# A change to a kernel

A Trainium2 kernel in Tile. Each change is traced through the code before it is run; then its result is given, and at the end why.

## The inputs

From the reference program:

~~~python
D_MODEL = 1024
BATCH = 1
SEQ = 512
DEPTH = 1
PLE_DIM = 256
D_RG = D_MODEL // 2
RG_BLOCKS = 8
RG_BLOCK = D_RG // RG_BLOCKS
CONV_WIDTH = 4
RG_C = 8.0
D_HG = D_MODEL // 2
HG_HEAD_DIM = 128
HG_HEADS = D_HG // HG_HEAD_DIM
HG_CHUNK = 64
D_MIX = D_RG + D_HG
D_IN = 2 * D_RG + 4 * D_HG
EPS = 1e-6
DEPTH_2 = 4
CTX_LEN = 256
GRID_W = 64
N_MIXERS = 3
N_CONV_LAYERS = (DEPTH_2 + 2) // N_MIXERS
N_RWKV_LAYERS = (DEPTH_2 + 1) // N_MIXERS
N_ATTN_LAYERS = DEPTH_2 // N_MIXERS
CONV_WIDTH_2 = 31
RWKV_HEAD = 64
RWKV_HEADS = D_MODEL // RWKV_HEAD
DECAY_LORA = 64
ICLR_LORA = 64
ATTN_HEAD = 128
ATTN_Q_HEADS = D_MODEL // 64
ATTN_KV_HEADS = ATTN_Q_HEADS // 2
ATTN_GROUP = ATTN_Q_HEADS // ATTN_KV_HEADS
ATTN_QW = ATTN_Q_HEADS * ATTN_HEAD
ATTN_KVW = ATTN_KV_HEADS * ATTN_HEAD
Q_BLOCK = 128
ROPE_THETA = 10000.0
AXIS_DIM = ATTN_HEAD // 2
NORM_EPS = 1e-6
LN_EPS = 1e-5
GN_EPS = 64e-5
_drawn_inputs = setup_inputs
def setup_inputs(seed=0):
    out = dict(first_inputs(seed))
    for name, value in second_inputs(seed + 1).items():
        if name != "x":
            out[name + "_2"] = value
    return out
def setup_inputs(seed=0):
    import zlib
    import numpy as np
    out = dict(_drawn_inputs(seed))
    spreads = {}
    factors = {'conv_b': 2.735,
     'rg_ba': 8.0,
     'rg_bx': 6.442,
     'hg_lb': 8.0,
     'ple_norm_w': 2.824,
     'b_ple_gate': 2.79,
     'norm_g_2': 2.88,
     'conv_db_2': 4.808,
     'conv_ln_g_2': 5.447,
     'conv_ln_b_2': 6.332,
     'rwkv_w1_2': 8.0,
     'rwkv_w2_2': 8.0,
     'rwkv_a0_2': 3.354,
     'rwkv_a1_2': 2.955,
     'rwkv_a2_2': 2.873,
     'rwkv_ln_g_2': 8.0,
     'rwkv_ln_b_2': 8.0,
     'attn_q_g_2': 8.0,
     'attn_k_g_2': 8.0,
     'final_g_2': 2.864}
    for name, (base, spread) in spreads.items():
        noise = np.random.default_rng([zlib.crc32(name.encode()), seed]).standard_normal(out[name].shape)
        drawn = base * np.exp(spread * noise) if base else spread * noise
        out[name] = jnp.asarray(drawn.astype(out[name].dtype))
    for name, factor in factors.items():
        out[name] = (out[name] * factor).astype(out[name].dtype)
    return out
~~~

## The kernel

This version passes the check below. Parts that the changes do not touch are left out, as marked.

~~~python
import math
from contextlib import ExitStack
import numpy as np
import concourse.bass as bass
import concourse.tile as tile
from concourse import mybir
from concourse._compat import with_exitstack
F32 = mybir.dt.float32
F32R = mybir.dt.float32r
AF = mybir.ActivationFunctionType
ALU = mybir.AluOpType
AX = mybir.AxisListType
PSUM = bass.MemoryType.PSUM
DRAM = bass.MemoryType.DRAM
P = 128
D = 1024
T = 512
TC = 256
TA = T + TC
KT = D // P
TILES = [0, 128, 256, 384]
EPS = 1e-6
T3=0
WPRIO = 200
CPRIO = 800
FB=[int(c) for c in "2221122333"]
RB=2
LB=8
BA=[int(c) for c in "0100"]
NE=2
DQ=lambda nc,i: {"s":nc.sync,"a":nc.scalar,"p":nc.gpsimd}["ssss"[i]]
WB=3
AP=[int(c) for c in "11"]
LT=2
MS=9
CB=4
CK=256
HP1=60
# ... lines 39 to 45 stand in the diff
    ("hg_lb", 8), ("hg_norm_w", 1), ("ple_norm_w", 8), ("norm_g_2", 32), ("c_2", 8), ("c_ctx_2", 8),
    ("mod_b_2", 96), ("conv_db_2", 16), ("conv_ln_g_2", 16), ("conv_ln_b_2", 16), ("conv_dw_2", 496),
    ("rwkv_mu_2", 48), ("rwkv_w0_2", 16), ("rwkv_a0_2", 16), ("rwkv_k_k_2", 8), ("rwkv_k_a_2", 8),
    ("rwkv_r_k_2", 8), ("rwkv_ln_g_2", 8), ("rwkv_ln_b_2", 8),
]
COL = {}
_n = 0
for _name, _c in VECS:
    COL[_name] = _n
    _n += _c
NCOL = _n
NGRP = (NCOL + P - 1) // P
class Ctx:
    pass
class K:
    def __init__(self, tc, ins, taps=None):
        self.tc = tc
        self.nc = tc.nc
        self.ins = ins
        self.taps = taps or {}
        self.es = ExitStack()
        self.wprio = WPRIO
    def tap(self, name, ap):
        if name in self.taps:
            self.nc.sync.dma_start(self.taps[name], ap)
    def pool(self, es, name, bufs=1, **kw):
        return es.enter_context(self.tc.tile_pool(name=name, bufs=bufs, **kw))
    def setup(self):
        nc, es = self.nc, self.es
        self.const = self.pool(es, "const")
        self.small = self.pool(es, "small", bufs=3)
        self.open_w(side="right")
        self.ident = self.const.tile([P, P], F32, name="ident")
        self.cols = self.const.tile([P, NCOL], F32, name="cols")
        self.eps6 = self.const.tile([P, 1], F32, name="eps6")
        nc.vector.memset(self.eps6, EPS)
        self.eps5 = self.const.tile([P, 1], F32, name="eps5")
        nc.vector.memset(self.eps5, 1e-5)
        self.inv_d = self.const.tile([P, P], F32, name="inv_d")
        nc.vector.memset(self.inv_d, 1.0 / D)
        self.eps12 = self.const.tile([P, 1], F32, name="eps12")
        nc.vector.memset(self.eps12, 1e-12)
        self.epsg = self.const.tile([P, 1], F32, name="epsg")
        nc.vector.memset(self.epsg, 256e-5)
        self.KC, self.KA, self.NK = KC_OFF, KC_OFF["ka"], KC_OFF["nk"]
    def open_w(self, bufs=WB, **kw):
        self.wes = ExitStack()
        self.wpool = self.pool(self.wes, "wpool", bufs=bufs, **kw)
        self.open_psum()
    def close_w(self):
        self.pes.close()
        self.wes.close()
    def open_psum(self):
        self.pes = ExitStack()
        self.pmm = self.pool(self.pes, "pmm", bufs=6, space=PSUM)
        self.ptr = self.pool(self.pes, "ptr", bufs=2, space=PSUM)
    def open_stream(self, **kw):
        self.ses = ExitStack()
        return self.pool(self.ses, "stream", **kw).tile([P, 4, D], F32, name="X")
    def open_ctx(self, **kw):
        return self.pool(self.ses, "streamc", **kw).tile([P, 2, D], F32, name="XC")
    def mm(self):
        return self.pmm.tile([P, 512], F32, name="mm")
    def close_stream(self):
        self.ses.close()
    def load_cols(self, g0, g1):
        with self.tc.tile_pool(name="colp", bufs=2) as pool:
            self._load_cols(pool, g0, g1)
    def _load_cols(self, pool, g0, g1):
        nc = self.nc
        for g in range(g0, g1):
            r0, r1 = g * P, min(NCOL, (g + 1) * P)
            rows = pool.tile([P, P], F32, name="rows")
            for name, cnt in VECS:
                a, b = max(COL[name], r0), min(COL[name] + cnt, r1)
                if a >= b:
                    continue
                src = self.ins[name]
                nd = len(src.shape)
                if nd > 1:
# ... lines 126 to 134 left out
    def split_w(self, raw, n, eng="act"):
# ... lines 136 to 142 left out
        nc.vector.tensor_tensor(lo[:, :n], raw, hi[:, :n].bitcast(F32), ALU.subtract)
# ... lines 144 to 199 left out
    def normed_T(self, X, gain, pool):
# ... lines 201 to 203 left out
        with self.tc.tile_pool(name="ntw", bufs=1) as work:
# ... lines 205 to 210 left out
            for k in range(KT):
# ... lines 212 to 216 left out
                nc.vector.scalar_tensor_tensor(lo[:, k, :], ps, g, hi[:, k, :].bitcast(F32), ALU.mult, ALU.subtract)
        return hi, lo
    def split_x(self, hi, lo, x, act=False):
# ... lines 220 to 224 left out
        nc.vector.tensor_tensor(lo, x, hi.bitcast(F32), ALU.subtract)
    def first_block(self, X):
        nc, ins = self.nc, self.ins
        with ExitStack() as es:
            big = self.pool(es, "fb")
            mix = big.tile([P, KT, T], F32, name="mix")
            with ExitStack() as es2:
# ... lines 232 to 256 left out
                ab, e, z, z2, acc, c4, c4n = [up.tile([P, 4], F32, name=f"sp{i}") for i in range(7)]
# ... lines 258 to 264 left out
                nc.vector.tensor_scalar(acc, z2, 1.0 / 17.0, 1.0 / 15.0, ALU.mult, ALU.add)
                for q in (13, 11, 9, 7, 5, 3, 1):
                    nc.vector.tensor_tensor(acc, acc, z2, ALU.mult)
                    nc.vector.tensor_scalar(acc, acc, 1.0 / q, None, ALU.add)
                nc.vector.tensor_tensor(acc, acc, z, ALU.mult)
                nc.vector.tensor_scalar(ab, ab, 0.0, None, ALU.max)
                nc.vector.scalar_tensor_tensor(acc, acc, 2.0, ab, ALU.mult, ALU.add)
                nc.vector.tensor_scalar(c4, acc, -4.0, None, ALU.mult)
                nc.vector.tensor_scalar(c4n, acc, 4.0, None, ALU.mult)
# ... lines 274 to 314 left out
                nc.vector.tensor_tensor(e0, l0, m, ALU.subtract)
                nc.vector.tensor_tensor(e1, l1, m, ALU.subtract)
# ... lines 317 to 336 left out
                for hf in range(2):
# ... lines 338 to 375 left out
                    nc.vector.tensor_tensor(b3, blast.unsqueeze(2).to_broadcast([P, 16, 64]), b3, ALU.subtract)
# ... lines 377 to 442 left out
        with ExitStack() as es2:
# ... lines 444 to 449 left out
            for k in range(2):
# ... lines 451 to 454 left out
                nc.vector.tensor_tensor(pl[:, k, :], ps, ph[:, k, :].bitcast(F32), ALU.subtract)
# ... lines 456 to 586 left out
    def residual(self, work, gate, x, t, ns, ps):
        nc = self.nc
        tmp = work.tile([P, 512], F32, name="restmp", bufs=2)
        nc.vector.tensor_tensor(tmp, ps, gate[:, ns], ALU.mult)
        nc.vector.tensor_tensor(x[:, t, ns], x[:, t, ns], tmp, ALU.add)
    def conv_layer(self, i, X, XC):
# ... lines 593 to 606 left out
        with ExitStack() as es:
            es2 = es.enter_context(ExitStack())
            hp = self.pool(es2, "cvh", side="right")
            hh, hl = self.hT_split(segs, gs, sh, hp)
            yp = self.pool(es, "cv")
            sg = yp.tile([P, KT, W], F32, name="sg")
            cv = yp.tile([P, KT, W], F32, name="cvo")
            warm = yp.tile([P, 1], F32, name="warm")
            dwh = yp.tile([P, 32, KT], F32, name="dwh")
            nc.vector.memset(dwh[:, 31, :], 0.0)
            nc.vector.tensor_scalar(dwh.rearrange("p a b -> p (a b)")[:, 0:31 * KT], self.col("conv_dw_2", 248 * j, 248), 0.5, None, ALU.mult)
            dwq = yp.tile([P, 4, 8, KT], F32, name="dwq")
            ps = self.ptr.tile([P, 512], F32, name="tr")
            for g in range(4):
                for q in range(4):
                    nc.tensor.matmul(ps[32 * q:32 * q + 32, 64 * g:64 * g + 64], self.ident[:, 32 * g:32 * g + 32],
                                     dwh[:, q::4, :], start=True, stop=True)
            nc.scalar.activation(dwq.rearrange("p g m k -> p (g m k)"), ps[:, 0:256], AF.Copy)
            id32 = yp.tile([P, 32], F32, name="id32")
            nc.vector.tensor_reduce(id32, self.ident.rearrange("p (g c) -> p c g", g=4), axis=AX.X, op=ALU.add)
            shift = yp.tile([P, W], F32, name="shift")
            sel = yp.tile([P, 2, P], F32, name="lnsel")
            for i in range(2):
                nc.vector.tensor_tensor(sel[:, i, :], self.ident[:, 32 * i:32 * i + 1].to_broadcast([P, P]),
                                        self.ident[:, 64 + 32 * i:65 + 32 * i].to_broadcast([P, P]), ALU.add)
            if ns == 2:
                nc.gpsimd.memset(sg[:, :, 256:272], 0.0)
                nc.gpsimd.memset(shift[:, 256:272], 0.0)
                nc.gpsimd.memset(cv[:, :, 256:272], 0.0)
            sums = [self.mm()]
            if ns == 2:
                sums.insert(0, self.ptr.tile([P, 512], F32, name="tr"))
            for ps in sums:
                nc.tensor.matmul(ps[:, 0:1], self.inv_d, self.inv_d[:, 0:1], start=True, stop=True)
            with es2:
                xh, xl = (lambda k: hh[:, k, :]), (lambda k: hl[:, k, :])
                work = self.pool(es2, "cvw", bufs=2)
                def proj(sec, kt):
                    ps = [self.mm() for _ in range(ns)]
                    self.linear_fm([ps[q][:, :lens[q]] for q in range(ns)], w_in, sec * D + kt * P, xh, xl, spans)
                    return ps
                def gate(kt):
                    ps = proj(2, kt)
                    for q in range(ns):
                        nc.scalar.activation(sg[:, kt, offs[q]:offs[q] + lens[q]], ps[q][:, :lens[q]], AF.Silu)
                def gated(kt):
                    pb, pa = proj(1, kt), proj(0, kt)
                    yp_ = work.tile([P, W + 32], F32, name="ypad", bufs=3)
                    nc.gpsimd.memset(yp_[:, 0:15], 0.0)
                    if ns == 2:
                        nc.gpsimd.memset(yp_[:, 271:287], 0.0)
                    nc.gpsimd.memset(yp_[:, W + 15:W + 32], 0.0)
                    with self.tc.high_priority(offset=CPRIO):
                        for q in range(ns):
                            y = yp_[:, 15 + offs[q]:15 + offs[q] + lens[q]]
                            nc.scalar.activation(y, pb[q][:, :lens[q]], AF.Tanh, scale=0.5)
                            nc.vector.scalar_tensor_tensor(y, y, 1.0, pa[q][:, :lens[q]], ALU.add, ALU.mult)
                    return yp_
                def spread(kt, yp_):
                    w = work.tile([P, 8, 4, 32], F32, name="wst", bufs=1)
                    nc.vector.tensor_tensor(w, dwq[:, :, :, kt].rearrange("p g m -> p m g").unsqueeze(3).to_broadcast([P, 8, 4, 32]),
                                            id32.unsqueeze(1).unsqueeze(1).to_broadcast([P, 8, 4, 32]), ALU.mult)
                    y4 = work.tile([P, 4, W + 28], F32, name="y4", bufs=1)
                    for g in range(4):
                        for q in range(4):
                            nc.sync.dma_start(y4[32 * q:32 * q + 32, g, :], yp_[32 * g:32 * g + 32, q:q + W + 28])
                    return y4, w
                def conv_pe(kt, y4, w):
                    ps = [self.mm() for _ in range(ns)]
                    for q in range(ns):
                        for m in range(8):
                            for g in range(4):
                                nc.tensor.matmul(ps[q][32 * g:32 * g + 32, :lens[q]], w[:, m, g, :],
                                                 y4[:, g, offs[q] + 4 * m:offs[q] + 4 * m + lens[q]], start=m == 0, stop=m == 7)
                    for q in range(ns):
                        sl = slice(offs[q], offs[q] + lens[q])
                        nc.vector.scalar_tensor_tensor(cv[:, kt, sl], ps[q][:, :lens[q]], self.col("conv_db_2", 8 * j + kt),
                                                       shift[:, sl], ALU.add, ALU.subtract)
                def conv_dve(kt, yp_):
                    acc = cv[:, kt, :]
                    nc.vector.tensor_scalar(acc, yp_[:, 0:W], dwh[:, 0, kt:kt + 1], self.col("conv_db_2", 8 * j + kt),
                                            ALU.mult, ALU.add)
                    for tap in range(1, 31):
                        nc.vector.scalar_tensor_tensor(acc, yp_[:, tap:tap + W], dwh[:, tap, kt:kt + 1], acc, ALU.mult, ALU.add)
                    if kt:
                        nc.vector.tensor_tensor(acc, acc, shift, ALU.subtract)
                def shift_of(kt):
                    acc = cv[:, kt, :]
                    for q in range(ns):
                        ps, sl = self.mm(), slice(offs[q], offs[q] + lens[q])
                        nc.tensor.matmul(ps[:, :lens[q]], self.inv_d, acc[:, sl], start=True, stop=True)
                        nc.scalar.activation(shift[:, sl], ps[:, :lens[q]], AF.Copy, scale=float(KT))
                    nc.vector.tensor_tensor(acc, acc, shift, ALU.subtract)
                def sums_of(kt):
                    for q in range(ns):
                        rhs, sl = [], slice(offs[q], offs[q] + lens[q])
                        for k in (kt, kt + 1):
                            sq = work.tile([P, 512], F32, name="sq")
                            nc.scalar.activation(sq[:, :lens[q]], cv[:, k, sl], AF.Square)
                            rhs += [cv[:, k, sl], sq[:, :lens[q]]]
                        if kt == KT - 2 and ns == 1:
                            nc.scalar.activation(warm, sq[:, 0:1], AF.Sqrt)
                        for i, x in enumerate(rhs):
                            nc.tensor.matmul(sums[q][32 * i:32 * i + 32, :lens[q]], self.inv_d[:, 0:32], x,
                                             start=kt == 0, stop=kt == KT - 2)
# ... lines 712 to 725 stand in the diff
                        sums_of(kt - 3)
                gate(KT - 2)
                conv_pe(KT - 1, *ops[KT - 1])
                sums_of(KT - 2)
                gate(KT - 1)
            self.wprio = WPRIO
            with ExitStack() as es2:
                op = self.pool(es2, "cvo", side="right")
                hi = op.tile([P, KT, W], F32R, name="cy_hi")
                lo = op.tile([P, KT, W], F32R, name="cy_lo")
                es3 = es2.enter_context(ExitStack())
                work = self.pool(es3, "cvlw", bufs=2)
                mean = work.tile([P, W], F32, name="mean", bufs=1)
                rstd = work.tile([P, W], F32, name="rstd", bufs=1)
                if ns == 2:
                    nc.gpsimd.memset(mean[:, 256:272], 0.0)
                    nc.gpsimd.memset(rstd[:, 256:272], 1.0)
                ssb = work.tile([P, W], F32, name="ssb", bufs=1)
                stat = [[self.mm(), self.mm()] for _ in range(ns)]
                for q in range(ns):
                    sv = ssb[:, offs[q]:offs[q] + lens[q]]
                    nc.scalar.activation(sv, sums[q][:, :lens[q]], AF.Copy)
                    for i in range(2):
                        nc.tensor.matmul(stat[q][i][:, :lens[q]], sel[:, i, :], sv, start=True, stop=True)
                chunks = [(0, 0, CK), (0, CK, 512)] if ns == 1 else [(0, 0, 256), (1, 0, 512)]
                chunks = [(a + offs[q], b + offs[q], stat[q][0][:, a:b], stat[q][1][:, a:b]) for q, a, b in chunks]
                def norm(k, a, b, eng):
                    y = cv[:, k, a:b]
                    eng.tensor_tensor(y, y, mean[:, a:b], ALU.subtract)
                    nc.vector.tensor_tensor(y, y, rstd[:, a:b], ALU.mult)
                    nc.scalar.activation(y, y, AF.Silu, scale=self.col("conv_ln_g_2", 8 * j + k),
                                         bias=self.col("conv_ln_b_2", 8 * j + k))
                    nc.vector.tensor_tensor(y, y, sg[:, k, a:b], ALU.mult)
                    nc.scalar.activation(hi[:, k, a:b], y, AF.Copy)
                    nc.vector.tensor_tensor(lo[:, k, a:b], y, hi[:, k, a:b].bitcast(F32), ALU.subtract)
                for a, b, s1, s2 in chunks:
                    nc.scalar.activation(rstd[:, a:b], s1, AF.Square)
                for a, b, s1, s2 in chunks:
                    nc.vector.tensor_tensor(rstd[:, a:b], s2, rstd[:, a:b], ALU.subtract)
                    nc.scalar.activation(rstd[:, a:b], rstd[:, a:b], AF.Sqrt, bias=self.eps5)
                for a, b, s1, s2 in chunks:
                    nc.scalar.activation(mean[:, a:b], s1, AF.Copy)
                for c, (a, b, s1, s2) in enumerate(chunks):
                    with self.tc.high_priority(offset=HP1 if c == 0 else 0):
                        nc.vector.reciprocal(rstd[:, a:b], rstd[:, a:b])
                        norm(0, a, b, nc.gpsimd)
                for k in range(1, KT):
                    norm(k, 0, W, nc.gpsimd)
                es3.close()
                work = self.pool(es2, "cvrw", bufs=2)
                gates = [self.bcast_cols(op, f"gate{q}", lambda k, s=s: ga[:, k, s:s + 1]) for q, (x, nt, s) in enumerate(segs)]
                tiles = [(q, t) for q, (x, nt, s) in enumerate(segs) for t in range(nt)]
                for nh in range(2):
                    nsl = slice(nh * 512, (nh + 1) * 512)
                    def done(jj, t, ps, nsl=nsl):
                        q, tt = tiles[jj]
                        self.residual(work, gates[q], segs[q][0], tt, nsl, ps)
                    self.linear_tm(w_out, nh * 512, lambda k: hi[:, k, :], lambda k: lo[:, k, :],
                                   [offs[q] + t * P for q, t in tiles], done, last=1 + nh * (LG - 1))
    def final(self, X, out):
        nc = self.nc
        with ExitStack() as es:
            st = self.pool(es, "fin", bufs=2)
            fw = self.bcast_row("fg", self.ins["final_g_2"], st)
            rstd = self.rms_rstd(X, 4, st)
            ov = out.rearrange("o (t p) n -> p (o t) n", p=P)
            for i in range(4):
                nc.vector.scalar_tensor_tensor(X[:, i, :], X[:, i, :], rstd[:, i:i + 1], fw, ALU.mult, ALU.mult)
                nc.sync.dma_start(ov[:, i, :], X[:, i, :])
    def rwkv_layer(self, X, XC):
        nc, ins, tc = self.nc, self.ins, self.tc
        NP, H = 8, 16
        dh = 0.5 * math.exp(-0.5)
        gs, sh, ga = self.modulation(1)
        dram = lambda name, shape: tc.dram_tile(list(shape), F32, name=name)
        xd, xcd = dram("x_spill", (P, 4, D)), dram("xc_spill", (P, 2, D))
        k_d, rn_d = dram("k_d", (NP, P, TA)), dram("rn_d", (H, TA))
        r_d = dram("r_d", (NP, P, TA))
        f_d, ar_d = [[dram(f"{n}{d}_d", (12, P, NP, 2, 64)) for d in range(2)] for n in ("f", "ar")]
        pc_d = dram("pc_d", (2, P, NP, 12))
# ... lines 806 to 865 left out
        def lerped(n, first=False):
            his, los = [], []
            for k in range(KT):
                if first:
                    nc.gpsimd.tensor_tensor(xx[:, k, :], h[:, k, 0:WH], h[:, k, 2:WH + 2], ALU.add)
                    nc.vector.scalar_tensor_tensor(xx[:, k, :], xx[:, k, :], 0.5, h[:, k, 1:WH + 1], ALU.mult, ALU.subtract)
# ... lines 872 to 875 left out
        def low_rank():
            for nm, n, outs in (("rwkv_w1_2", 1, t1), ("rwkv_a1_2", 4, a1)):
# ... lines 878 to 899 left out
                for d in range(2):
                    nc.scalar.activation(outs[d][hs[0]], hi[hs[d]].bitcast(F32), AF.Copy)
                    nc.vector.tensor_tensor(outs[d][hs[1]], t[hs[d]], hi[hs[d]].bitcast(F32), ALU.subtract)
# ... lines 903 to 993 left out
        def features(p):
            lw = []
            for src in (w2, a2):
# ... lines 997 to 1002 left out
                nc.vector.tensor_tensor(wl, w32[hs[0]], wh[hs[0]].bitcast(F32), ALU.subtract)
# ... lines 1004 to 1331 left out
        for nh in range(2):
# ... lines 1333 to 1335 left out
            def done_v(j, t, ps, nh=nh, lnb=lnb):
# ... lines 1337 to 1345 left out
                nc.vector.tensor_tensor(vc, p3, bc(m), ALU.subtract)
# ... lines 1347 to 1380 left out
        with ExitStack() as es:
# ... lines 1382 to 1387 left out
            for t in early + late:
# ... lines 1389 to 1395 left out
                for q in range(2):
# ... lines 1397 to 1402 left out
                    nc.vector.tensor_tensor(lo[:, 4 * q:4 * q + 4, rows], p3, hv.bitcast(F32), ALU.subtract)
# ... lines 1404 to 1418 left out
    def attn_layer(self, X, XC):
# ... lines 1420 to 1426 left out
        with ExitStack() as esl:
# ... lines 1428 to 1439 left out
            def split(hi, lo, x):
                nc.gpsimd.tensor_scalar(hi, x, 1.0, 1.0, ALU.mult, ALU.mult)
                (nc.gpsimd if AP[0] else nc.vector).tensor_tensor(lo, x, hi.bitcast(F32), ALU.subtract)
# ... lines 1443 to 1554 left out
            with ExitStack() as es:
# ... lines 1556 to 1592 left out
                def probs(hd, kt):
# ... lines 1594 to 1599 left out
                    nc.vector.tensor_tensor(u.tl, pt, u.th.bitcast(F32), ALU.subtract)
                def values(hd, kt, th, tl):
# ... lines 1602 to 1607 left out
                    if kt == 5:
# ... lines 1609 to 1614 left out
                        for a, n, hi, lo in parts(hd):
                            nc.scalar.activation(hi, g4[:, a:a + n], AF.Copy)
                            (nc.gpsimd if AP[1] else nc.vector).tensor_tensor(lo, g4[:, a:a + n], hi.bitcast(F32), ALU.subtract)
# ... lines 1618 to 1638 left out
            with ExitStack() as es:
                op = self.pool(es, "ato", side="right")
                work = self.pool(es, "atow", bufs=2, side="right")
                gate = self.bcast_cols(op, "agate", lambda k: ga[:, k, 0:1])
                for nh in range(2):
                    nsl = slice(nh * 512, (nh + 1) * 512)
                    self.linear_tm(w_out, nh * 512, lambda k: Gated(k, 0), lambda k: Gated(k, 1), TILES,
                                   lambda j, t, ps, nsl=nsl: self.residual(work, gate, X, j, nsl, ps), kts=16,
# ... lines 1647 to 1763 left out
~~~

## The check

Each version is built for the chip and then run in the instruction-level simulator with its race detector on. The run must end, and the outputs must be finite and agree with the reference within bounds. A version can fail by a data race, a semaphore race, a deadlock, NaN or inf, wrong values, a read of memory that it has not written, or a refusal by the build. The simulator fills memory that was never written with NaN and refuses most reads of bytes that still belong to an earlier tile. Tile gives a tile its slot at its first write; tiles of one tag take their slots in the order in which the code first writes them, while other ready work may be reordered; a deadlock over slots is found when the kernel is built.

## Change 1, to the kernel above

~~~diff
--- before.py
+++ after.py
@@ -39,7 +39,6 @@
 LG=2
 EXP=[int(c) for c in "0001"]
 NAS=[[int(c) for c in x] for x in "00001121200000 00000101000000 00000010100000".split()]
-GL=2
 PEK=((2,4,6,7),(3,6,7))
 VECS = [
     ("norm_mix_w", 8), ("conv_w", 16), ("conv_b", 4), ("rg_ba", 4), ("rg_bx", 4), ("rg_lambda", 4),
@@ -712,14 +711,14 @@
                 on_pe, ops, self.wprio = PEK[ns - 1], {}, CPRIO
                 for kt in range(KT):
                     yp_ = gated(kt)
-                    if kt == 1:
+                    if kt == 2:
                         shift_of(0)
                     if kt in on_pe:
                         ops[kt] = spread(kt, yp_)
                     else:
                         conv_dve(kt, yp_)
-                    if kt >= GL:
-                        gate(kt - GL)
+                    if kt == 1 or kt > 2:
+                        gate(max(0, kt - 2))
                     if kt - 1 in on_pe:
                         conv_pe(kt - 1, *ops[kt - 1])
                     if kt % 2 and kt > 2:
~~~

### Trace

1. The diff, in order.
   - Hunk 1 removes the module constant `GL=2`.
   - Hunk 2a turns `if kt == 1:` into `if kt == 2:` before `shift_of(0)`. It touches the SBUF tiles `shift` and `cv[:, 0, :]`, plus one `mm` PSUM tile per segment.
   - Hunk 2b replaces `if kt >= GL: gate(kt - GL)` by `if kt == 1 or kt > 2: gate(max(0, kt - 2))`. It touches `sg[:, kt, ...]`, `ns` `mm` tiles per call, and the weights read by `proj(2, kt)`.

2. Hunk 1: does any name still use `GL`? The printed uses were `kt >= GL` and `kt - GL`, and both are gone. `LG` in `last=1 + nh * (LG - 1)` is another name, still defined as `LG=2`. Left-out lines could use `GL`, but nothing printed does. Closed as far as the printed lines go.

3. Hunk 2b: is each gate computed exactly once?
   - kt=0: none. kt=1: `gate(max(0, -1))` is `gate(0)`. kt=2: neither condition holds, so none.
   - kt=3 gives gate 1, kt=4 gives 2, kt=5 gives 3, kt=6 gives 4, kt=7 gives 5.
   - After the loop, `gate(KT - 2)` and `gate(KT - 1)` give 6 and 7.

   All of `sg[:, 0..7, :]` is written once, before `norm` reads it. Only gate 0 moves, from kt=2 to kt=1, and its operands `xh`, `xl` and `w_in` exist before the loop. Coverage closes.

4. Hunk 2b: can the `mm` tag run out? It has `bufs=6`, and `sums` holds one `mm` tile for the layer (with ns=2 the other sum is a `tr` tile), which leaves five. `gated` needs 2*ns = 4 at most, released by `AF.Tanh` and the `scalar_tensor_tensor`. `gate` needs 2, released by `AF.Silu`. `shift_of` takes one per segment, released by its `AF.Copy`. Each consumer follows its own matmuls in the code and needs no later `mm` tile, so the slots come back. No cycle.

5. Hunk 2a: who reads `shift` before kt=2? The PE sets are `PEK=((2,4,6,7),(3,6,7))`, chosen by `PEK[ns - 1]`.
   - kt=0 is in neither set: `conv_dve(0)` runs, and `if kt:` is false, so `shift` is not read.
   - kt=1 is in neither set either: `conv_dve(1, yp_)` runs. Its 31 taps write `cv[:, 1, :]`, then `if kt:` holds and `nc.vector.tensor_tensor(acc, acc, shift, ALU.subtract)` reads all W columns of `shift`.
   - kt=2: `shift_of(0)` is now emitted, and its `nc.scalar.activation(shift[:, sl], ...)` is the first write of the data columns.

   Before the change, `shift_of(0)` stood ahead of `conv_dve(1)` in the same trip.

6. Does another line fill `shift` in time? It is created by `shift = yp.tile([P, W], F32, name="shift")`. With ns=2, `nc.gpsimd.memset(shift[:, 256:272], 0.0)` fills only the 16 gap columns; columns 0:256 and 272 onward stay unwritten. With ns=1 the memset does not run at all. No other printed line writes `shift` before kt=2.

7. Could scheduling move the later write ahead of the read? The read is traced first, so the `activation` into `shift` is a write after read on the same bytes. Tile tracks that dependency and keeps the write behind the subtract. The stale read therefore occurs on every schedule, and it is ordered, so no race arises.

8. What follows at later trips? At kt=2, `shift_of(0)` reads the complete `cv[:, 0, :]`, writes `shift`, and centres channel tile 0. From then on `conv_dve` for kt>2 and `conv_pe` (first called at kt=3 with ns=1, at kt=4 with ns=2) read a written `shift`. Only `cv[:, 1, :]` is spoilt. `sums_of(0)` at kt=3 squares `cv[:, 1, sl]` and feeds it to the `inv_d` matmul, so spoilt values there would spread to the mean, `rstd` and output.

9. Which failure is met first? The unwritten bytes either hold the simulator's NaN fill or still belong to an earlier tile, whose read is refused. Both are a read of memory this version has not written, and the spoilt values of step 8 come after it. With ns=1 the read also precedes the tile's first write, which gives it its slot; whether the build objects there is not shown, so a build refusal remains a smaller possibility. How the ns=1 and ns=2 calls are ordered lies in left-out lines, but both contain the fault.

10. Weighing: the gate reordering and the removed constant look harmless. The delayed `shift_of(0)` leaves `conv_dve(1)` subtracting an unwritten `shift` for either value of ns, certain on every schedule. The forecast is a failure by a read of never-written memory, with NaN downstream as the runner-up.

Verdict before the run: it reads memory that it has not written, or goes out of bounds (chance of passing: 2 in 100).

### Result

The version read memory that it had not written, or went out of bounds.

~~~text
RuntimeError: Attempt to read data for sbuf tensor shift_3111 (id: 357) accessed memory that's potentially conflicting with
  - hT_lo_2407 (line 202, 
~~~

## Trying a fix

Step 5 found it: `shift_3111` is the tile that `conv_dve(1)` subtracts unwritten, and its bytes still belong to `hT_lo_2407`, line 202, where the message is cut. The repair must defer that subtraction until after the delayed `shift_of(0)`, keeping the delay itself.

~~~diff
--- before.py
+++ after.py
@@ -688,5 +688,5 @@
                     for tap in range(1, 31):
                         nc.vector.scalar_tensor_tensor(acc, yp_[:, tap:tap + W], dwh[:, tap, kt:kt + 1], acc, ALU.mult, ALU.add)
-                    if kt:
+                    if kt > 1:
                         nc.vector.tensor_tensor(acc, acc, shift, ALU.subtract)
                 def shift_of(kt):
@@ -714,4 +714,5 @@
                     if kt == 2:
                         shift_of(0)
+                        nc.vector.tensor_tensor(cv[:, 1, :], cv[:, 1, :], shift, ALU.subtract)
                     if kt in on_pe:
                         ops[kt] = spread(kt, yp_)
~~~

`shift` is now written before every read, and `cv[:, 1, :]` receives the same single subtraction after its taps and before `sums_of(0)` at kt=3. Tile 1 is in neither PE set, so nothing is subtracted twice. The patch adds no tile and no PSUM use. The remaining risk is a second fault in the moved gate or the shifted `mm` order, which looks small because every consumer directly follows its matmuls. Chance of passing: 93 in 100.

The patched version passed the check.

The pass confirms that the deferred subtraction ends the refused read and leaves outputs within bounds; the patched version was not run on a chip. It cures the fault and keeps both the delayed `shift_of(0)` and the early `gate(0)`. It gives up only the subtraction of tile 1 at kt=1, which now waits until kt=2. Neither hunk was tested alone. The new line relies on tile 1 being outside both `PEK` sets.

## Why change 1 failed

The rule, that for most reads every byte must have been written by its own tile before it is read, comes from the stated check. In the kernel before the change, `if kt == 1:` put `shift_of(0)` ahead of `conv_dve(1)` in the same trip, so the data columns of `shift` were filled first. A chip would be harmed too: the code makes channel tile 1 subtract leftover bytes rather than the common shift (not run).

The trace in hindsight. Steps 5 and 6 decided it, and both hold. Recounted, the gates still cover 0 to 7 once each, and the first `conv_pe` calls fall at kt=3 and kt=4 as stated. Step 9 left open NaN fill, another tile's bytes or a build refusal; the run settled on another tile's bytes. It does not say which ns was running. Step 8 names the later `conv_dve` readers as kt>2 and so misses one: with ns=2, tile 2 is in no PE set, and `conv_dve(2)` reads `shift` at kt=2, after `shift_of(0)` in that trip, so only tile 1 is still spoilt. Step 4 rested partly on the unseen `linear_fm`; the patched version, which keeps the gate order, passed. Step 2 rested on left-out lines for other uses of `GL`; no missing name was reported.

To carry over. When a call that first fills a shared tile is moved to a later loop trip, list, from the call's old place in its old trip to its new place in the new trip, which branches run and whether they read that tile, and follow the reader's own guard (`if kt:`) as well as the moved condition.
